# A change to a kernel

A Trainium2 kernel in Tile. Each change is traced through the code before it is run; then its result is given, and at the end why.

## The inputs

From the reference program:

~~~python
D_MODEL = 1024
BATCH = 1
SEQ = 256
DEPTH = 2
N_MIXERS = 2
HEAD_DIM = 64
N_MIX_HEADS = 12
W_MIX = N_MIX_HEADS * HEAD_DIM
N_MEM_HEADS = 4
W_MEM = N_MEM_HEADS * HEAD_DIM
N_MEM = 256
GMLP_CHUNK = 128
MOBA_BLOCK = 256
MOBA_TOPK = 3
MOBA_Q_BLOCK = 64
D_FF = int(math.ceil(8 * D_MODEL / 3 / 256) * 256)
ALPHA = (2.0 * DEPTH) ** 0.25
BETA = (8.0 * DEPTH) ** -0.25
LN_EPS = 1e-5
kernel_name = "hybrid_gmlp_moba_memxattn_deepnorm"
_drawn_inputs = setup_inputs
def setup_inputs(seed: int = 0) -> dict:
    key = jax.random.key(seed)
    ks = jax.random.split(key, 16)
    n_a = (DEPTH + 1) // 2
    n_b = DEPTH // 2
    D = D_MODEL
    nrm = jax.random.normal
    f32 = jnp.float32
    return {
        "x": nrm(ks[0], (BATCH, SEQ, D), f32),
        "mem": nrm(ks[1], (BATCH, N_MEM, D), f32),
        "a_w_in": nrm(ks[2], (n_a, D, 2 * W_MIX + W_MEM), f32) * D ** -0.5,
        "a_ln_v_g": 1.0 + 0.02 * nrm(ks[3], (n_a, W_MIX), f32),
        "a_ln_v_b": 0.02 * nrm(ks[4], (n_a, W_MIX), f32),
        "a_w_s": nrm(ks[5], (n_a, N_MIX_HEADS, GMLP_CHUNK, GMLP_CHUNK), f32) * GMLP_CHUNK ** -0.5,
        "a_b_s": 1.0 + 0.1 * nrm(ks[6], (n_a, N_MIX_HEADS, GMLP_CHUNK), f32),
        "b_w_in": nrm(ks[7], (n_b, D, 3 * W_MIX + W_MEM), f32) * D ** -0.5,
        "w_mem_kv": nrm(ks[8], (DEPTH, D, 2 * W_MEM), f32) * D ** -0.5,
        "w_mix_out": nrm(ks[9], (DEPTH, W_MIX + W_MEM, D), f32) * (W_MIX + W_MEM) ** -0.5 * BETA,
        "ln_mix_g": 1.0 + 0.02 * nrm(ks[10], (DEPTH, D), f32),
        "ln_mix_b": 0.02 * nrm(ks[11], (DEPTH, D), f32),
        "w_ffn_in": nrm(ks[12], (DEPTH, D, 2 * D_FF), f32) * D ** -0.5,
        "w_ffn_out": nrm(ks[13], (DEPTH, D_FF, D), f32) * D_FF ** -0.5 * BETA,
        "ln_ffn_g": 1.0 + 0.02 * nrm(ks[14], (DEPTH, D), f32),
        "ln_ffn_b": 0.02 * nrm(ks[15], (DEPTH, D), f32),
    }
def setup_inputs(seed=0):
    import zlib
    import numpy as np
    out = dict(_drawn_inputs(seed))
    spreads = {}
    factors = {'a_ln_v_g': 99.127, 'a_ln_v_b': 97.308, 'a_b_s': 9.893, 'mem': 3.043, 'w_mem_kv': 2.908}
    for name, (base, spread) in spreads.items():
        noise = np.random.default_rng([zlib.crc32(name.encode()), seed]).standard_normal(out[name].shape)
        drawn = base * np.exp(spread * noise) if base else spread * noise
        out[name] = __import__('jax').numpy.asarray(drawn.astype(out[name].dtype))
    for name, factor in factors.items():
        out[name] = (out[name] * factor).astype(out[name].dtype)
    return out
~~~

## The kernel

This version passes the check below. Parts that the changes do not touch are left out, as marked.

~~~python
import numpy as np
import concourse.bass as bass
import concourse.tile as tile
from concourse import mybir
from concourse.masks import make_identity
F32 = mybir.dt.float32
F32R = mybir.dt.float32r
BF16 = mybir.dt.bfloat16
AF = mybir.ActivationFunctionType
ALU = mybir.AluOpType
AX = mybir.AxisListType
PSUM = bass.MemoryType.PSUM
P = 128
D = 1024
T = 256
KT = D // P
W_MIX = 768
W_MEM = 256
# ... lines 19 to 24 stand in the diff
SPLIT_BUFS = 5
NFF = D_FF // 256
ALPHA = 4.0 ** 0.25
EPS = 1e-5
NEG = -1e30
def weight_units():
    u = [(f"v{i}", 2 * W_MIX) for i in range(4)]
    u += [(n, 2048) for n in ("qm0", "u0", "u1", "u2", "km0", "vm0")]
    u += [(f"o0_{i}", 2048) for i in range(4)]
    u += [("km1", 2048), ("vm1", 2048)]
    u += ffn_units(0, 1)
    u += [(f"bv{i}", 2 * W_MIX) for i in range(4)]
    u += [("qm1", 2048)]
    u += [(f"qk{i}", 2048) for i in range(6)]
    u += [(f"o1_{i}", 2048) for i in range(4)]
    u += ffn_units(1, 1)
    return u
def ffn_units(l, ahead):
    u = []
    for c in range(NFF):
        u += [(f"g{l}_{c}", 2048), (f"f{l}_{c}", 2048)]
        if c >= ahead and c <= NFF - 3:
            u += [(f"w{l}_{c - ahead}", 2048)]
    u += [(f"w{l}_{c}", 2048) for c in range(NFF - 3, NFF)]
# ... lines 49 to 55 left out
class Stream:
    def __init__(self, nc, rawp, splp, wflat, split, first):
        self.nc, self.rawp, self.splp, self.wflat, self.split = nc, rawp, splp, wflat, split
        self.units = weight_units()
        self.names = [n for n, _ in self.units]
        self.raw, self.hl = {}, {}
        self.loaded = self.split_u = first
        self.pos = 0
        self.finished = set()
        self.oldest = 0
    def unit_ap(self, name):
        off, n = OFFS[name]
        return self.wflat[off:off + P * n].rearrange("(p n) -> p n", p=P)
    def load_ahead(self):
        while self.loaded < len(self.units) and self.loaded < self.split_u + RAW_BUFS:
            name, n = self.units[self.loaded]
            raw = self.rawp.tile([P, 2048], F32, tag="raw", name=f"raw_{name}")
            self.nc.sync.dma_start(raw[:, :n], self.unit_ap(name))
            self.raw[name] = raw
            self.loaded += 1
    def piece(self):
        if self.split_u >= len(self.units) or self.split_u >= self.oldest + SPLIT_BUFS:
            return False
        self.load_ahead()
# ... lines 80 to 86 stand in the diff
        if self.pos == n:
            self.pos = 0
            self.split_u += 1
            self.load_ahead()
        return True
    def get(self, name):
        i = self.names.index(name)
        while self.split_u <= i:
            assert self.piece(), name
        return self.hl[name]
    def done(self, name):
        self.finished.add(name)
        while self.oldest < len(self.names) and self.names[self.oldest] in self.finished:
            self.oldest += 1
def build(nc, tc, ins, out):
    ET = mybir.EngineType
    with (
        tc.tile_pool(name="const", bufs=1) as const,
        tc.tile_pool(name="raw", bufs=RAW_BUFS) as rawp,
        tc.tile_pool(name="spl", bufs=SPLIT_BUFS) as splp,
        tc.tile_pool(name="act", bufs=1) as actp,
        tc.tile_pool(name="small", bufs=8) as small,
        tc.tile_pool(name="ps", bufs=4, space=PSUM) as ps,
        tc.manual_schedule(engines={ET.PE}),
    ):
        def split(hi, lo, src):
            nc.scalar.copy(hi, src)
            nc.vector.tensor_sub(lo, src, hi.bitcast(F32))
        def acc_tile(name):
            return ps.tile([P, 512], F32, tag="acc", name=name)
        def mm_tile(name):
            return ps.tile([P, 512], F32, tag="mm", name=name)
        def work_tile(name):
            return actp.tile([P, 512], F32, tag="work", name=name, bufs=10)
        def sm(name, n=1):
            return small.tile([P, n], F32, tag=f"sm{n}", name=name)
        def bcast_row(row, n):
            return row.rearrange("(o n) -> o n", o=1).to_broadcast([P, n])
        def flat(s):
            return s.rearrange("p a b -> p (a b)") if len(s.shape) == 3 else s
        stream = Stream(nc, rawp, splp, ins["w"], split, first=4)
        def mm(o, lhsT, rhs, start, stop):
            nc.tensor.matmul(o, lhsT, rhs, start=start, stop=stop)
        va = [[acc_tile(f"va{tt}{h}") for h in range(2)] for tt in range(2)]
        xT = actp.tile([P, 2, KT, T], F32R, tag="xT", name="x0T")
        xraw = actp.tile([P, 2, D], F32, tag="gb", name="x0raw").rearrange("p a (k t) -> p (a k) t", t=T)
        warm = const.tile([P, P], BF16, name="warm")
        nc.vector.memset(warm, 0.0)
        mhalf = const.tile([P, 1], F32, name="mhalf")
        nc.vector.memset(mhalf, -0.5)
        wt = mm_tile("warmup")
        for i in range(WARM):
            nc.tensor.matmul(wt[:, :P], warm, warm, start=True, stop=True)
        ident = const.tile([P, P], F32, name="ident")
# ... lines 141 to 151 stand in the diff
            hl = splp.tile([P, 2, 2048], F32R, tag="spl", name=f"spl_v{i}")
            vws.append(hl)
            for k in range(2):
                kk = 2 * i + k
                nc.sync.dma_start(xraw[:, kk, :], ins["xT"][kk * P:(kk + 1) * P, :])
                nh = 2 if kk == 0 else 1
                cuts = [(k * W_MIX + h * W_MIX // nh, k * W_MIX + (h + 1) * W_MIX // nh) for h in range(nh)]
                for c0, c1 in cuts:
                    nc.sync.dma_start(raw[:, c0:c1], stream.unit_ap(f"v{i}")[:, c0:c1])
                split(xT[:, 0, kk, :], xT[:, 1, kk, :], xraw[:, kk, :])
                for c0, c1 in cuts:
                    split(hl[:, 0, c0:c1], hl[:, 1, c0:c1], raw[:, c0:c1])
                w = hl[:, :, :2 * W_MIX].rearrange("p s (k c) -> p s k c", k=2)
                for h in range(2):
                    for n, (a, b) in enumerate(PASSES):
                        for tt in range(2):
                            mm(va[tt][h][:, :384], xT[:, a, kk, tt * P:(tt + 1) * P], w[:, b, k, h * 384:(h + 1) * 384],
                               kk == 0 and n == 0, kk == KT - 1 and n == 2)
            stream.done(f"v{i}")
        def x_of(t):
            return lambda s, k: t[:, s, k, :]
        def ws_proj(pst, w, xs, cols=(0, 1)):
            wv = w.rearrange("p s (k c) -> p s k c", k=KT)
# ... lines 175 to 181 stand in the diff
                mm(pst, xs(a)[:, tt * P:(tt + 1) * P], wsl(b), first and n == 0, last and n == 2)
# ... lines 183 to 210 stand in the diff
                sl = slice(tt * P, (tt + 1) * P)
                split(xT_new[:, 0, 4 * h:4 * h + 4, sl], xT_new[:, 1, 4 * h:4 * h + 4, sl],
                      pt.rearrange("p (k t) -> p k t", k=4))
        def load_gb(l, which):
            t = actp.tile([P, 2, D], F32, tag="gb", name=f"gb{l}{which}")
            nc.sync.dma_start(t[:, 0, :], bcast_row(ins[f"ln_{which}_g"][l, :], D))
            nc.sync.dma_start(t[:, 1, :], bcast_row(ins[f"ln_{which}_b"][l, :], D))
            return t
        class Softmax:
            def __init__(self, s, parts, nm):
                self.p, self.parts = work_tile(f"p{nm}"), parts
                self.z = sm(f"z{nm}", 2)
                m = sm(f"m{nm}", 2)
                if len({hi - lo for lo, hi in parts}) == 1:
                    nc.vector.tensor_reduce(m, s.rearrange("p (n k) -> p n k", n=len(parts)), AX.X, ALU.max, negate=True)
                else:
                    for i, (lo, hi) in enumerate(parts):
                        nc.vector.tensor_reduce(m[:, i:i + 1], s[:, lo:hi], AX.X, ALU.max, negate=True)
                for i, (lo, hi) in enumerate(parts):
                    nc.scalar.activation(self.p[:, lo:hi], s[:, lo:hi], AF.Exp, bias=m[:, i:i + 1], accum_out=self.z[:, i:i + 1])
            def normalise(self):
# ... lines 232 to 256 stand in the diff
            for pair in range(2):
                o = mm_tile(f"pvm{nm}{pair}")
                for k in range(2):
                    for j in range(2):
                        h = 2 * pair + j
                        mm(o[HD * j:HD * j + HD, :T], vm[:, k, h * HD:(h + 1) * HD], pts[h][:, k * 256:(k + 1) * 256],
                           k == 0, k == 1)
                split(mix[6 + pair][:, 0, :], mix[6 + pair][:, 1, :], o[:, :T])
        def mem_v(name, memx):
            w = stream.get(name)
            wv = w.rearrange("p s (k c) -> p s k c", k=KT)
            t = mm_tile(f"p{name}").rearrange("p (t c) -> p t c", t=2)
            sb = actp.tile([P, 2, W_MEM], F32, tag="vm", name=f"s{name}")
# ... lines 270 to 290 stand in the diff
                    for h in range(2):
                        mm(acc[h], lhs(a), rhs(b, h * 512, h * 512 + 512), first and a == 0 and b == 0, last and a == 1)
        def closing(acc, terms, ln):
            for p, (c0, c1) in enumerate(PIECES):
                for i, (lhs, rhs) in enumerate(terms):
                    for a in range(2):
                        for b in range(2 - a):
                            mm(acc[c0 // 512][:, c0 % 512:c0 % 512 + c1 - c0], lhs(a), rhs(b, c0, c1),
                               False, i == len(terms) - 1 and a == 1)
                ln.piece(p)
        class OutProj:
            def __init__(self, l, mix, nm):
                self.l, self.mix, self.nm = l, mix, nm
                self.acc = [[acc_tile(f"op{nm}{tt}{h}") for h in range(2)] for tt in range(2)]
            def term(self, tt, k):
                def rhs(b, c0, c1):
                    w = stream.get(f"o{self.l}_{k // 2}").rearrange("p s (k c) -> p s k c", k=2)
                    return w[:, b, k % 2, c0:c1]
                return lambda a: self.mix[k][:, a, tt * P:(tt + 1) * P], rhs
            def step(self, tt, ks, first=False):
                for i, k in enumerate(ks):
                    acc_mms(self.acc[tt], *self.term(tt, k), first and i == 0, False)
            def close(self, tt, ks, xres, gb):
                ln = LayerNorm(tt, xres, self.acc[tt], self.nm)
                closing(self.acc[tt], [self.term(tt, k) for k in ks], ln)
                if tt == 1:
                    for i in range(4):
                        stream.done(f"o{self.l}_{i}")
                ln.finish(gb)
        class Ffn:
            def __init__(self, l, xs, xres, nm):
                self.l, self.xs, self.xres, self.nm = l, xs, xres, nm
                self.hts, self.acc = {}, None
            def alloc(self):
                self.acc = [[acc_tile(f"fo{self.nm}{tt}{h}") for h in range(2)] for tt in range(2)]
            def ht_tile(self, c):
                if c not in self.hts:
                    self.hts[c] = actp.tile([P, 2, 512], F32R, tag="hm", name=f"ht{self.nm}{c}", bufs=4).rearrange(
                        "p s (k t) -> p s k t", k=2)
                return self.hts[c]
            def chunk_in(self, c):
                l, nm = self.l, self.nm
                pg = mm_tile(f"pg{nm}{c}").rearrange("p (j t) -> p j t", j=2)
                ws_proj(pg, stream.get(f"g{l}_{c}"), self.xs)
                stream.done(f"g{l}_{c}")
                sg = work_tile(f"sg{nm}{c}")
                nc.scalar.activation(sg, flat(pg), AF.Silu)
                pu = mm_tile(f"pu{nm}{c}").rearrange("p (j t) -> p j t", j=2)
                ws_proj(pu, stream.get(f"f{l}_{c}"), self.xs)
                stream.done(f"f{l}_{c}")
# ... lines 341 to 343 left out
                split(ht[:, 0], ht[:, 1], src)
            def chunk_in_tm(self, c, tt, pt, part):
                name = f"{'gf'[part]}{self.l}_{c}"
                w = stream.get(name).rearrange("p s (k c) -> p s k c", k=KT)
                for k in range(KT):
                    ts_pass(pt[:, part * 256:part * 256 + 256], lambda a: self.xs(a, k), lambda b: w[:, b, k, :], tt,
                            k == 0, k == KT - 1)
                if tt == 1:
                    stream.done(name)
                if part == 0:
                    return None
                sg = work_tile(f"sg{self.nm}{c}{tt}")
                nc.scalar.activation(sg[:, :256], pt[:, :256], AF.Silu)
                nc.vector.tensor_mul(sg[:, :256], sg[:, :256], pt[:, 256:512])
                def finish():
                    ht = self.ht_tile(c)
                    tp = mm_tile(f"tp{self.nm}{c}{tt}")
                    for k in range(2):
                        nc.tensor.transpose(tp[:, k * P:(k + 1) * P], sg[:, k * P:(k + 1) * P], ident)
                    sl = slice(tt * P, (tt + 1) * P)
                    split(ht[:, 0, :, sl], ht[:, 1, :, sl], tp[:, :2 * P].rearrange("p (k t) -> p k t", k=2))
                return finish
            def term(self, c, k, tt):
                def rhs(b, c0, c1):
# ... lines 368 to 392 stand in the diff
            return memT[k // 2][:, s, k % 2, :]
        stream.get("qm0")
        gv = actp.tile([P, 2, D], F32, tag="gb", name="gv")[:, :, :W_MIX]
        nc.sync.dma_start(gv[:, 0, :], bcast_row(ins["a_ln_v_g"][0, :], W_MIX))
        nc.sync.dma_start(gv[:, 1, :], bcast_row(ins["a_ln_v_b"][0, :], W_MIX))
        mraws = []
        for i in range(4):
            mraw = work_tile(f"mraw{i}")
            nc.sync.dma_start(mraw.rearrange("p (k t) -> p k t", k=2),
                              ins["memT"][2 * i * P:(2 * i + 2) * P, :].rearrange("(k p) t -> p k t", p=P))
            mraws.append(mraw)
        wsT = actp.tile([P, 2, D], F32, tag="xres", name="wsT").rearrange("p a c -> p (a c)")[:, :12 * P]
        wsT = wsT.rearrange("p (g t) -> p g t", g=12)
        nc.sync.dma_start(wsT, ins["wsT"])
        nc.gpsimd.affine_select(
            out=wsT, in_=wsT, compare_op=ALU.is_ge, fill=0.0, base=0,
            pattern=[[0, 12], [1, P]], channel_multiplier=-1)
# ... lines 410 to 416 stand in the diff
            for tt in range(2):
                sl = slice(h * 384, (h + 1) * 384)
                nc.scalar.activation(vn[:, tt, sl], va[tt][h][:, :384], AF.Gelu_apprx_tanh)
                nc.vector.bn_stats(stv[tt][:, 6 * h:6 * h + 6], vn[:, tt, sl])
        uT = []
        for i in range(3):
            pu = mm_tile(f"pu{i}").rearrange("p (j t) -> p j t", j=2)
            ws_proj(pu, stream.get(f"u{i}"), xs)
            stream.done(f"u{i}")
            uT.append(work_tile(f"uT{i}"))
            nc.scalar.activation(uT[i], flat(pu), AF.Gelu_apprx_tanh)
        for j in range(4):
# ... lines 429 to 435 stand in the diff
            rs = sm(f"rsv{tt}")
            nc.vector.tensor_scalar_add(rs, mv[:, 1:2], EPS)
# ... lines 438 to 444 stand in the diff
                for c in range(2):
                    for g2 in range(2):
# ... lines 447 to 461 stand in the diff
        op = OutProj(0, mix, "a")
        op.step(0, [0, 1], first=True)
        xr = actp.tile([P, 2, D], F32, tag="xres", name="xres")
# ... lines 465 to 481 stand in the diff
        vm_part(1)
        ffn = Ffn(0, x_of(x1T), xres, "f")
        for c in range(NFF):
            ffn.chunk_in(c)
            if c == 1:
                ffn.alloc()
            if c == 4:
                gb = load_gb(0, "ffn")
# ... lines 490 to 503 stand in the diff
                            k == 0, k == KT - 1)
                if tt == 1 and k % 2:
# ... lines 506 to 546 stand in the diff
            return pts
        def att_pv(hp):
            o = mm_tile(f"pv{hp}")
            for j in range(2):
                h = 2 * hp + j
                rows = slice(j * HD, (j + 1) * HD)
                mm(o[rows, 0:256], vt[:, 0, h * HD:(h + 1) * HD], pTs[hp][j][:, 0:256], True, False)
# ... lines 554 to 588 stand in the diff
        op.step(1, [6], first=True)
        op.step(0, [3])
        op.close(0, [4, 5], xres, gb)
        op.step(1, [7, 0, 1, 2, 3])
        x3T = actp.tile([P, 2, KT, T], F32R, tag="xT", name="x3T")
        transpose_x(0, xres, x3T, "c")
        op.close(1, [4, 5], xres, gb)
        ffn = Ffn(1, x_of(x3T), xres, "g")
        pt = {}
        fin = []
        def tm(c, tt, part):
            if part == 0:
                pt[c, tt] = mm_tile(f"tm{c}{tt}")
            f = ffn.chunk_in_tm(c, tt, pt[c, tt], part)
            if f:
                fin.append(f)
        tm(0, 0, 0)
        tm(0, 0, 1)
        tm(1, 0, 0)
        transpose_x(1, xres, x3T, "c")
        tm(1, 0, 1)
        tm(0, 1, 0)
        fin.pop(0)()
        tm(0, 1, 1)
        fin.pop(0)()
        tm(1, 1, 0)
        fin.pop(0)()
        tm(1, 1, 1)
        ffn.alloc()
        ffn.chunk_out(0)
        fin.pop(0)()
        for c in range(2, NFF):
            ffn.chunk_in(c)
# ... lines 622 to 629 stand in the diff
def _pack(inp):
    a, b = inp["a_w_in"][0], inp["b_w_in"][0]
    kv, wo, fi, fo = inp["w_mem_kv"], inp["w_mix_out"], inp["w_ffn_in"], inp["w_ffn_out"]
    blk = {}
    for i in range(4):
        blk[f"v{i}"] = _cols(a, 2 * i, 2 * i + 2, W_MIX, 2 * W_MIX)
        blk[f"bv{i}"] = _cols(b, 2 * i, 2 * i + 2, 2 * W_MIX, 3 * W_MIX)
    blk["qm0"] = _cols(a, 0, KT, 2 * W_MIX, 2 * W_MIX + W_MEM)
    blk["qm1"] = _cols(b, 0, KT, 3 * W_MIX, 3 * W_MIX + W_MEM)
    for i in range(3):
        blk[f"u{i}"] = _cols(a, 0, KT, 256 * i, 256 * i + 256)
    for l in range(2):
        blk[f"km{l}"] = _cols(kv[l], 0, KT, 0, W_MEM)
        blk[f"vm{l}"] = _cols(kv[l], 0, KT, W_MEM, 2 * W_MEM)
        for i in range(4):
            blk[f"o{l}_{i}"] = _cols(wo[l], 2 * i, 2 * i + 2, 0, D)
        for c in range(NFF):
            blk[f"g{l}_{c}"] = _cols(fi[l], 0, KT, 256 * c, 256 * c + 256)
            blk[f"f{l}_{c}"] = _cols(fi[l], 0, KT, D_FF + 256 * c, D_FF + 256 * c + 256)
            blk[f"w{l}_{c}"] = _cols(fo[l], 2 * c, 2 * c + 2, 0, D)
    for i in range(6):
        q = b[:, 128 * i:128 * i + 128]
        k = b[:, W_MIX + 128 * i:W_MIX + 128 * i + 128]
        blk[f"qk{i}"] = _cols(np.concatenate([q, k], axis=1), 0, KT, 0, 256)
    flat = np.concatenate([blk[n].reshape(-1) for n, _ in weight_units()])
    return {
        "w": flat,
        "x": np.ascontiguousarray(inp["x"][0]),
        "xT": np.ascontiguousarray(inp["x"][0].T),
        "memT": np.ascontiguousarray(inp["mem"][0].T),
# ... lines 660 to 665 left out
def kernel(**inputs):
# ... lines 667 to 673 left out
    for n, a in arrays.items():
        feed[f"in_{n}"] = a
        aps[n] = nc.dram_tensor(f"in_{n}", a.shape, mybir.dt.from_np(a.dtype), kind="ExternalInput").ap()
    out = nc.dram_tensor("out_0", (T, D), F32, kind="ExternalOutput").ap()
# ... lines 678 to 680 left out
    return r.results[0]["out_0"].reshape(1, T, D)
~~~

## The check

Each version is built for the chip and then run in the instruction-level simulator with its race detector on. The run must end, and the outputs must be finite and agree with the reference within bounds. A version can fail by a data race, a semaphore race, a deadlock, NaN or inf, wrong values, a read of memory that it has not written, or a refusal by the build. The simulator fills memory that was never written with NaN and refuses most reads of bytes that still belong to an earlier tile. Tile gives a tile its slot at its first write; tiles of one tag take their slots in the order in which the code first writes them, while other ready work may be reordered; a deadlock over slots is found when the kernel is built.

## Change 1, to the kernel above

~~~diff
--- before.py
+++ after.py
@@ -19,6 +19,7 @@
 HD = 64
 D_FF = 2816
 PIECES = ((0, 512), (512, 1024))
+LAST_PIECES = ((0, 512), (512, 768), (768, 1024))
 PASSES = ((0, 0), (0, 1), (1, 0))
 WARM = 30
 RAW_BUFS = 3
@@ -80,7 +81,7 @@
         name, n = self.units[self.split_u]
         if self.pos == 0:
             self.hl[name] = self.splp.tile([P, 2, 2048], F32R, tag="spl", name=f"spl_{name}")
-        step = 1024 if n == 2048 else 768
+        step = 512
         hl, raw, c = self.hl[name], self.raw[name], self.pos
         self.split(hl[:, 0, c:c + step], hl[:, 1, c:c + step], raw[:, c:c + step])
         self.pos += step
@@ -141,11 +142,12 @@
         make_identity(nc, ident)
         identb = const.tile([P, P], BF16, name="identb")
         nc.gpsimd.tensor_copy(identb, ident)
-        maskb = const.tile([P, 2, P], BF16, name="maskb")
+        maskb = const.tile([P, 3, P], BF16, name="maskb")
         nc.gpsimd.memset(maskb, 0.0)
         nc.gpsimd.affine_select(
             out=maskb, in_=maskb, compare_op=ALU.is_ge, fill=NEG, base=0,
-            pattern=[[0, 2], [-1, P]], channel_multiplier=1)
+            pattern=[[0, 3], [-1, P]], channel_multiplier=1)
+        nc.gpsimd.memset(maskb[:, 1, :], 0.0)
         vws = []
         for i in range(4):
             raw = rawp.tile([P, 2048], F32, tag="raw", name=f"raw_v{i}")
@@ -175,7 +177,7 @@
             for j in cols:
                 for k in range(KT):
                     for n, (a, b) in enumerate(PASSES):
-                        mm(pst[:, j, :], wv[:, a, k, j * P:(j + 1) * P], xs(b, k),
+                        mm(pst[:, j % pst.shape[1], :], wv[:, a, k, j * P:(j + 1) * P], xs(b, k),
                            k == 0 and n == 0, k == KT - 1 and n == 2)
         def ts_pass(pst, xs, wsl, tt, first, last):
             for n, (a, b) in enumerate(PASSES):
@@ -183,28 +185,33 @@
         class LayerNorm:
             def __init__(self, tt, xres, acc, nm):
                 self.tt, self.r, self.acc, self.nm = tt, xres[tt], acc, nm
-                self.stats = sm(f"st{nm}{tt}", 6 * len(PIECES))
+                self.stats = sm(f"st{nm}{tt}", 18)
+                self.n = 0
             def piece(self, i):
                 c0, c1 = PIECES[i]
                 nc.vector.scalar_tensor_tensor(
                     self.r[:, c0:c1], self.r[:, c0:c1], ALPHA, self.acc[c0 // 512][:, c0 % 512:c0 % 512 + c1 - c0],
                     ALU.mult, ALU.add)
-                nc.vector.bn_stats(self.stats[:, 6 * i:6 * i + 6], self.r[:, c0:c1])
+                self.sums(c0, c1)
+            def sums(self, c0, c1):
+                nc.vector.bn_stats(self.stats[:, 6 * self.n:6 * self.n + 6], self.r[:, c0:c1])
+                self.n += 1
             def finish(self, gb, store=False):
                 r, tt = self.r, self.tt
                 mv = sm(f"mv{self.nm}{tt}", 2)
-                nc.vector.bn_aggr(mv, self.stats)
+                nc.vector.bn_aggr(mv, self.stats[:, :6 * self.n])
                 rs = sm(f"rs{self.nm}{tt}")
                 nc.vector.tensor_scalar_add(rs, mv[:, 1:2], EPS)
                 nc.gpsimd.tensor_tensor(rs, rs, mhalf, ALU.pow)
                 for sl in (slice(0, 512), slice(512, 1024)):
                     nc.vector.scalar_tensor_tensor(r[:, sl], r[:, sl], mv[:, 0:1], gb[:, 0, sl], ALU.subtract, ALU.mult)
-                for sl in (slice(0, 512), slice(512, 1024)):
+                for i, (c0, c1) in enumerate(LAST_PIECES if store else PIECES):
+                    sl = slice(c0, c1)
                     nc.vector.scalar_tensor_tensor(r[:, sl], r[:, sl], rs, gb[:, 1, sl], ALU.mult, ALU.add)
                     if store:
-                        nc.sync.dma_start(out[tt * P:(tt + 1) * P, sl], r[:, sl])
-        def transpose_x(tt, xres, xT_new, nm):
-            for h in range(2):
+                        (nc.scalar if i % 2 else nc.sync).dma_start(out[tt * P:(tt + 1) * P, sl], r[:, sl])
+        def transpose_x(tt, xres, xT_new, nm, hs=(0, 1)):
+            for h in hs:
                 pt = mm_tile(f"pt{nm}{tt}{h}")
                 for k in range(4):
                     nc.tensor.transpose(pt[:, k * P:(k + 1) * P], xres[tt][:, (4 * h + k) * P:(4 * h + k + 1) * P], ident)
@@ -232,25 +239,26 @@
                 nc.vector.reciprocal(self.z, self.z)
                 for i, (lo, hi) in enumerate(self.parts):
                     nc.vector.tensor_scalar_mul(self.p[:, lo:hi], self.p[:, lo:hi], self.z[:, i:i + 1])
-        def mem_scores(qm, km, nm):
+        def mem_scores(qa, k, nm, psum_tile):
+            ka, kl = k
             pr = []
             for h in range(4):
-                s = acc_tile(f"s{nm}{h}")
-                o = HD * (h % 2)
+                c, par = h // 2, h % 2
+                s = psum_tile[h](f"s{nm}{h}")
                 for q in range(2):
-                    mm(s[:, q * 256:(q + 1) * 256], qm[o:o + HD, h // 2, q * P:(q + 1) * P], km[o:o + HD, h // 2, :], True, True)
+                    score_mms(s[:, q * 256:(q + 1) * 256], qa[c][:, par, q * P:(q + 1) * P], ka[c][:, par, :], kl[:, c, :], par)
                 pr.append(Softmax(s, [(0, 256), (256, 512)], f"{nm}{h}"))
             return pr
-        def mem_transposes(pr, nm):
+        def mem_transposes(pr, nm, hs=range(4)):
             pts = []
-            for h in range(4):
+            for h in hs:
                 t = mm_tile(f"ptm{nm}{h}")
                 for q in range(2):
                     for k in range(2):
                         nc.tensor.transpose(t[:, k * 256 + q * P:k * 256 + (q + 1) * P],
                                             pr[h].p[:, q * 256 + k * P:q * 256 + (k + 1) * P], ident)
                 sb = work_tile(f"pTm{nm}{h}")
-                (nc.scalar.copy if h % 2 else nc.vector.tensor_copy)(sb, t)
+                nc.scalar.copy(sb, t)
                 pts.append(sb)
             return pts
         def mem_pv(pts, vm, mix, nm):
@@ -270,21 +278,47 @@
             def part(tt):
                 for k in range(KT):
                     ts_pass(t[:, tt, :], lambda a: memx(a, k), lambda b: wv[:, b, k, :], tt, k == 0, k == KT - 1)
-                nc.vector.tensor_copy(sb[:, tt, :], t[:, tt, :])
                 if tt == 1:
+                    nc.scalar.copy(sb, t)
                     stream.done(name)
                 return sb
             return part
-        def headsT(name, xs, tag, scale=None):
+        def rows(par):
+            return slice(HD * par, HD * par + HD), slice(HD - HD * par, 2 * HD - HD * par)
+        def stack_q(qa, t):
+            for par in range(2):
+                own, other = rows(par)
+                nc.scalar.mul(qa(par)[own], t[own], 0.125)
+                nc.vector.scalar_tensor_tensor(qa(par)[other], t[own], 0.125, qa(par)[own].bitcast(F32),
+                                               ALU.mult, ALU.subtract)
+        def stack_k(ka, kl, t):
+            for par in range(2):
+                own, other = rows(par)
+                nc.scalar.copy(ka(par)[own], t[own])
+                nc.scalar.copy(ka(par)[other], t[own])
+                nc.vector.tensor_sub(kl[own], t[own], ka(par)[own].bitcast(F32))
+        def score_mms(s, q, k, kl, par, start=True):
+            own, _ = rows(par)
+            mm(s, q, k, start, False)
+            mm(s, q[own], kl[own], False, True)
+        def proj_t(name, xs):
             t = mm_tile(f"h{name}").rearrange("p (j t) -> p j t", j=2)
             ws_proj(t, stream.get(name), xs)
             stream.done(name)
-            sb = actp.tile([P, 2, T], F32, tag=tag, name=f"hs{name}")
-            if scale is not None:
-                nc.scalar.mul(sb, t, scale)
-            else:
-                nc.vector.tensor_copy(sb, t)
-            return sb
+            return t
+        def mem_q(name, xs):
+            qa = [actp.tile([P, 2, T], F32R, tag=f"qm{c}", name=f"q{name}{c}") for c in range(2)]
+            t = proj_t(name, xs)
+            for c in range(2):
+                stack_q(lambda par: qa[c][:, par, :], t[:, c, :])
+            return qa
+        def mem_k(name, memx):
+            ka = [actp.tile([P, 2, T], F32R, tag=f"mix{6 + c}", name=f"k{name}{c}") for c in range(2)]
+            kl = actp.tile([P, 2, T], F32R, tag="km", name=f"kl{name}")
+            t = proj_t(name, memx)
+            for c in range(2):
+                stack_k(lambda par: ka[c][:, par, :], kl[:, c, :], t[:, c, :])
+            return ka, kl
         def acc_mms(acc, lhs, rhs, first, last):
             for a in range(2):
                 for b in range(2 - a):
@@ -368,25 +402,37 @@
                     w = stream.get(f"w{self.l}_{c}").rearrange("p s (k c) -> p s k c", k=2)
                     return w[:, b, k, c0:c1]
                 return lambda a: self.hts[c][:, a, k, tt * P:(tt + 1) * P], rhs
-            def chunk_out(self, c):
+            def chunk_out(self, c, last=False):
                 for tt in range(2):
                     for k in range(2):
-                        acc_mms(self.acc[tt], *self.term(c, k, tt), c == 0 and k == 0, False)
+                        acc_mms(self.acc[tt], *self.term(c, k, tt), c == 0 and k == 0, last and tt == 1 and k == 1)
                 stream.done(f"w{self.l}_{c}")
-            def end(self, gb, mid, store):
-                for tt in range(2):
-                    for c in range(NFF - 3, NFF - 1):
-                        for k in range(2):
-                            acc_mms(self.acc[tt], *self.term(c, k, tt), False, False)
-                        if tt == 1:
-                            stream.done(f"w{self.l}_{c}")
-                    if tt == 1 and mid:
-                        mid()
-                    ln = LayerNorm(tt, self.xres, self.acc[tt], self.nm)
-                    closing(self.acc[tt], [self.term(NFF - 1, k, tt) for k in range(2)], ln)
+            def end_tile(self, tt, mid=None):
+                for c in range(NFF - 3, NFF - 1):
+                    for k in range(2):
+                        acc_mms(self.acc[tt], *self.term(c, k, tt), False, False)
                     if tt == 1:
-                        stream.done(f"w{self.l}_{NFF - 1}")
-                    ln.finish(gb, store)
+                        stream.done(f"w{self.l}_{c}")
+                if mid:
+                    mid()
+                ln = LayerNorm(tt, self.xres, self.acc[tt], self.nm)
+                closing(self.acc[tt], [self.term(NFF - 1, k, tt) for k in range(2)], ln)
+                if tt == 1:
+                    stream.done(f"w{self.l}_{NFF - 1}")
+                return ln
+            def last_tile(self, tt):
+                ln = LayerNorm(tt, self.xres, self.acc[tt], self.nm)
+                for h, (c0, c1) in enumerate(PIECES):
+                    nc.vector.scalar_tensor_tensor(ln.r[:, c0:c1], ln.r[:, c0:c1], ALPHA, self.acc[tt][h], ALU.mult, ALU.add)
+                terms = [self.term(c, k, tt) for c in range(NFF - 3, NFF) for k in range(2)]
+                for c0, c1 in LAST_PIECES:
+                    t = mm_tile(f"last{c0}")[:, :c1 - c0]
+                    for i, (lhs, rhs) in enumerate(terms):
+                        for n, (a, b) in enumerate(PASSES):
+                            mm(t, lhs(a), rhs(b, c0, c1), i == 0 and n == 0, i == len(terms) - 1 and n == 2)
+                    nc.vector.tensor_add(ln.r[:, c0:c1], ln.r[:, c0:c1], t)
+                    ln.sums(c0, c1)
+                return ln
         xs = x_of(xT)
         memT = []
         def memx(s, k):
@@ -410,7 +456,7 @@
         bsB = actp.tile([P, 6, P], F32, tag="bsB", name="bsB")
         for j in range(2):
             nc.sync.dma_start(bsB[j * HD:(j + 1) * HD, :, :], ins["bs"][j:j + 1, :, :].to_broadcast([HD, 6, P]))
-        qm = headsT("qm0", xs, "qm", scale=0.125)
+        qm = mem_q("qm0", xs)
         vn = actp.tile([P, 2, W_MIX], F32, tag="vbig", name="vn")
         stv = [sm(f"stv{tt}", 12) for tt in range(2)]
         for h in range(2):
@@ -429,7 +475,7 @@
             t = actp.tile([P, 2, 512], F32R, tag="hm", name=f"memT{j}", bufs=4)
             split(t[:, 0, :], t[:, 1, :], mraws[j])
             memT.append(t.rearrange("p s (k t) -> p s k t", k=2))
-        km = headsT("km0", memx, "km")
+        km = mem_k("km0", memx)
         for tt in range(2):
             mv = sm(f"mvv{tt}", 2)
             nc.vector.bn_aggr(mv, stv[tt])
@@ -438,7 +484,7 @@
             nc.gpsimd.tensor_tensor(rs, rs, mhalf, ALU.pow)
             nc.vector.scalar_tensor_tensor(vn[:, tt, :], vn[:, tt, :], mv[:, 0:1], gv[:, 0, :], ALU.subtract, ALU.mult)
             nc.vector.scalar_tensor_tensor(vn[:, tt, :], vn[:, tt, :], rs, gv[:, 1, :], ALU.mult, ALU.add)
-        mix = [actp.tile([P, 2, T], F32R, tag=f"mix{k}", name=f"mix0_{k}") for k in range(KT)]
+        mix = [actp.tile([P, 2, T], F32R, tag=f"mix{k}", name=f"mix0_{k}") for k in range(6)]
         for jj in range(3):
             sv = acc_tile(f"sv{jj}").rearrange("p (j c t) -> p j c t", j=2, c=2)
             for j in range(2):
@@ -447,15 +493,16 @@
                         g = 2 * (2 * jj + j) + g2
                         mm(sv[g2 * HD:(g2 + 1) * HD, j, c, :], vn[:, c, g * HD:(g + 1) * HD], wsT[:, g, :], True, True)
             wk = work_tile(f"gt{jj}").rearrange("p (j c t) -> p j c t", j=2, c=2)
-            for c in range(2):
-                nc.vector.tensor_add(wk[:, :, c, :], sv[:, :, c, :], bsB[:, 2 * jj:2 * jj + 2, :])
+            bias = bsB[:, 2 * jj:2 * jj + 2, :].rearrange("p (j o) t -> p j o t", o=1).to_broadcast([P, 2, 2, P])
+            nc.vector.tensor_add(wk, sv, bias)
+            wf = wk.rearrange("p j c t -> p (j c t)")
+            nc.vector.tensor_mul(wf, wf, uT[jj])
             for j in range(2):
-                wf = wk[:, j, :, :].rearrange("p c t -> p (c t)")
-                nc.vector.tensor_mul(wf, wf, uT[jj][:, j * T:(j + 1) * T])
-                split(mix[2 * jj + j][:, 0, :], mix[2 * jj + j][:, 1, :], wf)
+                split(mix[2 * jj + j][:, 0, :], mix[2 * jj + j][:, 1, :], wf[:, j * T:(j + 1) * T])
         vm_part = mem_v("vm0", memx)
         vm = vm_part(0)
-        pr = mem_scores(qm, km, "m0")
+        pr = mem_scores(qm, km, "m0", (acc_tile, acc_tile, mm_tile, mm_tile))
+        mix += [actp.tile([P, 2, T], F32R, tag=f"mix{k}", name=f"mix0_{k}") for k in range(6, KT)]
         vm_part(1)
         for p in pr:
             p.normalise()
@@ -465,17 +512,18 @@
         xres = [xr[:, tt, :] for tt in range(2)]
         for tt in range(2):
             nc.sync.dma_start(xres[tt], ins["x"][tt * P:(tt + 1) * P, :])
+        gb = load_gb(0, "mix")
+        op.step(0, [2, 3, 4])
         pts = mem_transposes(pr, "0")
-        op.step(0, [2, 3])
+        op.step(0, [5])
         mem_pv(pts, vm, mix, "0")
-        gb = load_gb(0, "mix")
-        op.step(0, [4, 5])
+        op.step(1, [0], first=True)
         op.close(0, [6, 7], xres, gb)
         x1T = actp.tile([P, 2, KT, T], F32R, tag="xT", name="x1T")
-        op.step(1, range(0, 6), first=True)
+        op.step(1, range(1, 6))
         op.close(1, [6, 7], xres, gb)
         transpose_x(0, xres, x1T, "a")
-        km1 = headsT("km1", memx, "km")
+        km1 = mem_k("km1", memx)
         vm_part = mem_v("vm1", memx)
         vm1 = vm_part(0)
         transpose_x(1, xres, x1T, "a")
@@ -490,14 +538,17 @@
             if 1 <= c <= NFF - 3:
                 ffn.chunk_out(c - 1)
         x2T = actp.tile([P, 2, KT, T], F32R, tag="xT", name="x2T")
-        ffn.end(gb, lambda: transpose_x(0, xres, x2T, "b"), False)
+        ffn.end_tile(0).finish(gb)
+        ffn.end_tile(1, lambda: transpose_x(0, xres, x2T, "b")).finish(gb)
         xs = x_of(x2T)
         vt = actp.tile([P, 2, W_MIX], F32, tag="vbig", name="vt")
         for tt in range(2):
             acc = [acc_tile(f"bv{tt}{h}") for h in range(2)]
             for k in range(KT):
-                if tt == 0 and k == 6:
-                    transpose_x(1, xres, x2T, "b")
+                if tt == 0 and k == 7:
+                    transpose_x(1, xres, x2T, "b", (0,))
+                if tt == 1 and k == 0:
+                    transpose_x(1, xres, x2T, "b", (1,))
                 w = stream.get(f"bv{k // 2}")[:, :, :2 * W_MIX].rearrange("p s (k c) -> p s k c", k=2)
                 for h in range(2):
                     ts_pass(acc[h][:, :384], lambda a: xs(a, k), lambda b: w[:, b, k % 2, h * 384:(h + 1) * 384], tt,
@@ -506,41 +557,42 @@
                     stream.done(f"bv{k // 2}")
             for h in range(2):
                 (nc.scalar.copy if h else nc.vector.tensor_copy)(vt[:, tt, h * 384:(h + 1) * 384], acc[h][:, :384])
-        qm = headsT("qm1", xs, "qm", scale=0.125)
-        mix = [actp.tile([P, 2, T], F32R, tag=f"mix{k}", name=f"mix1_{k}") for k in range(KT)]
+        qm = mem_q("qm1", xs)
+        mix = [actp.tile([P, 2, T], F32R, tag=f"mix{k}", name=f"mix1_{k}") for k in range(6)]
         qks, prs, pTs = {}, {}, {}
         def qk_half(hp, j):
+            t = (acc_tile if j else mm_tile)(f"qk{hp}{j}")[:, :T].rearrange("p (j t) -> p j t", j=1)
+            ws_proj(t, stream.get(f"qk{hp}"), xs, (j,))
+            t = t[:, 0, :]
             if j == 0:
-                qks[hp] = (mm_tile(f"qk{hp}").rearrange("p (j t) -> p j t", j=2),
-                           work_tile(f"qks{hp}").rearrange("p (j t) -> p j t", j=2))
-            t, sb = qks[hp]
-            ws_proj(t, stream.get(f"qk{hp}"), xs, (j,))
-            if j == 0:
-                nc.scalar.mul(sb[:, 0, :], t[:, 0, :], 0.125)
+                st = actp.tile([P, 2, 512], F32R, tag="hm", name=f"qks{hp}", bufs=4).rearrange("p a (b t) -> p a b t", b=2)
+                kl = actp.tile([P, 2, T], F32R, tag="km", name=f"kl{hp}")[:, 0, :]
+                qks[hp] = st, kl
+                stack_q(lambda par: st[:, 0, par, :], t)
             else:
-                nc.vector.tensor_copy(sb[:, 1, :], t[:, 1, :])
                 stream.done(f"qk{hp}")
+                st, kl = qks[hp]
+                stack_k(lambda par: st[:, 1, par, :], kl, t)
         def scores(hp):
-            sb = qks[hp][1]
+            st, kl = qks[hp]
             ss = []
-            for j in range(2):
-                s = acc_tile(f"s{hp}{j}")
-                o = HD * j
-                q = sb[o:o + HD, 0, :]
-                k = sb[o:o + HD, 1, :]
-                mm(s[:, :256], identb, maskb.rearrange("p a b -> p (a b)"), True, False)
+            for par in range(2):
+                s = acc_tile(f"s{hp}{par}")
+                own, _ = rows(par)
+                q, k = st[:, 0, par, :], st[:, 1, par, :]
+                mm(s[:, :384], identb, maskb.rearrange("p a b -> p (a b)"), True, False)
                 mm(s[:, 0:128], q[:, 0:128], k[:, 0:128], False, False)
-                mm(s[:, 128:256], q[:, 128:256], k[:, 128:256], False, True)
-                mm(s[:, 256:384], q[:, 128:256], k[:, 0:128], True, True)
+                mm(s[:, 0:128], q[own, 0:128], kl[own, 0:128], False, False)
+                mm(s[:, 128:384], q[:, 128:256], k, False, False)
+                mm(s[:, 128:384], q[own, 128:256], kl[own], False, True)
                 ss.append(s)
             return [Softmax(s, [(0, 128), (128, 384)], f"b{hp}{j}") for j, s in enumerate(ss)]
         def att_t(hp):
             pts = []
             for j in range(2):
                 t = mm_tile(f"pt{hp}{j}")
-                nc.tensor.transpose(t[:, 0:128], prs[hp][j].p[:, 0:128], ident)
-                nc.tensor.transpose(t[:, 128:256], prs[hp][j].p[:, 256:384], ident)
-                nc.tensor.transpose(t[:, 256:384], prs[hp][j].p[:, 128:256], ident)
+                for c in range(3):
+                    nc.tensor.transpose(t[:, c * P:(c + 1) * P], prs[hp][j].p[:, c * P:(c + 1) * P], ident)
                 sb = work_tile(f"pT{hp}{j}")
                 (nc.scalar.copy if j else nc.vector.tensor_copy)(sb[:, :384], t[:, :384])
                 pts.append(sb)
@@ -554,35 +606,38 @@
                 mm(o[rows, 128:256], vt[:, 1, h * HD:(h + 1) * HD], pTs[hp][j][:, 256:384], False, True)
             split(mix[hp][:, 0, :], mix[hp][:, 1, :], o[:, :256])
         for i in range(6):
+            qk_half(i, 0)
             if i >= 2:
                 pTs[i - 2] = att_t(i - 2)
             if i >= 1:
                 prs[i - 1] = scores(i - 1)
-            qk_half(i, 0)
+            if i == 1:
+                for p in pr_mem:
+                    p.normalise()
             for p in prs.get(i - 1, []):
                 p.normalise()
+            qk_half(i, 1)
             if i == 0:
-                pr_mem = mem_scores(qm, km1, "m1")
+                pr_mem = mem_scores(qm, km1, "m1", (acc_tile, acc_tile, mm_tile, mm_tile))
+                mix += [actp.tile([P, 2, T], F32R, tag=f"mix{k}", name=f"mix1_{k}") for k in range(6, KT)]
+            if i == 1:
+                pts = mem_transposes(pr_mem, "1", (0, 1))
             if i >= 2:
                 att_pv(i - 2)
             if i == 2:
+                pts += mem_transposes(pr_mem, "1", (2, 3))
                 gb = load_gb(1, "mix")
-            if i == 0:
-                for p in pr_mem:
-                    p.normalise()
-            if i == 1:
-                pts = mem_transposes(pr_mem, "1")
-            qk_half(i, 1)
-            if i == 2:
+            if i == 3:
                 mem_pv(pts, vm1, mix, "1")
+        op = OutProj(1, mix, "c")
+        op.step(0, [6, 7], first=True)
         pTs[4] = att_t(4)
         prs[5] = scores(5)
-        op = OutProj(1, mix, "c")
-        op.step(0, [6, 7], first=True)
         for p in prs[5]:
             p.normalise()
+        op.step(0, [0])
         att_pv(4)
-        op.step(0, [0, 1])
+        op.step(0, [1])
         pTs[5] = att_t(5)
         op.step(0, [2])
         att_pv(5)
@@ -622,8 +677,9 @@
             if c == 4:
                 gb = load_gb(1, "ffn")
             if c <= NFF - 3:
-                ffn.chunk_out(c - 1)
-        ffn.end(gb, None, True)
+                ffn.chunk_out(c - 1, last=(c == NFF - 3))
+        ffn.end_tile(0).finish(gb, store=True)
+        ffn.last_tile(1).finish(gb, store=True)
 def _cols(w, k0, k1, c0, c1):
     n = k1 - k0
     return w[k0 * P:k1 * P, c0:c1].reshape(n, P, c1 - c0).transpose(1, 0, 2).reshape(P, -1)
~~~

### Trace

1. Hunks in order.
 - `LAST_PIECES` is new; stream pieces become 512 columns.
 - `maskb` grows to [P,3,P], with its middle block cleared.
 - `ws_proj` indexes `j % pst.shape[1]`.
 - `LayerNorm` stats become 18 wide (tag `sm18`), with a counter; stores split over two queues; `transpose_x` gains `hs`.
 - `mem_scores` takes stacked operands and mixes acc and mm banks.
 - `mem_q`/`mem_k` replace `headsT`, with tags `qm0`, `qm1`, `mix6`, `mix7`, `km`.
 - `end` splits into `end_tile` and `last_tile`.
 - The gate adds a broadcast bias.
 - The output projection and attention loop are reordered. Pair scores use `hm` and `km` tiles and a new column order.

2. Stream pieces. A 2048 unit takes c=0,512,1024,1536; a 1536 unit takes three. `pos == n` is reached exactly, so every column read later is written.

3. Mask and columns. `maskb` blocks are causal, zero, causal. Columns 0:128 hold q0k0. `mm(s[:, 128:384], q[:, 128:256], k, ...)` puts q1k0 at 128:256 and q1k1 at 256:384. Softmax parts (0,128),(128,384) match, and `att_t` transposes blocks 0,1,2 in place, so block 2 meets `vt[:, 1]` as printed. The first matmul starts all 384 columns, so the later ones accumulate. The new order is consistent.

4. Stacked operands. For par=1, own is 64:128 and other 0:64. `qa[own]` is high(q/8), `qa[other]` is q/8 minus high, and `ka` holds high(k) in both halves. K=128 gives qhi·khi + qlo·khi; `q[own]` with `kl[own]` adds qhi·klo. Both halves are written before the matmul. Does the subtraction have two SBUF inputs in different quadrants? No: `t[own]` is PSUM and `qa(par)[own]` is SBUF. ScalarE and VectorE, not GpSimd, touch PSUM here.

5. Memory score bank. Query tile q=1 starts in columns 256:512 of the bank that holds q=0's result. The Trainium skill's PSUM page says a starting matmul clears has-written bits over the bank, not data; q=0's group is already complete. Its values stand.

6. Tag `km`, one slot. `kl` of km1 is read by `mem_scores(qm, km1, "m1", ...)`, while `kl0` is first written in `qk_half(0, 1)`, earlier in the code. Is this a cycle? The VectorE write of `kl0` waits for the m1 matmuls. On PE those follow only qk00 and qk01 projections, and need qm1, km1 and psum slots. Acc holds qk01 plus two m1 tiles after the bv copies leave; mm holds qk00 plus two. None needs `kl0`; `scores(0)` reads it only at i=1. Ready work can pass the held subtraction, so there is no cycle. For hp=1, `scores(0)` precedes `qk_half(1, 1)`; hp=5 repeats that.

7. Tags `mix6`/`mix7`. The km0 tiles are read by m0 before `mix0_6` is first written in `mem_pv`. The km1 tiles are written after `op.close(1, [6, 7])` and read at i=0; `mix1_6` is written at i=3. The order closes both reuses.

8. Work and acc slots. At i=2 work holds four pm (two freed at i=1), pTm0,1 and the pair tiles; at i=3 it peaks at pTm0-3, pT1's two, then pb2's two with pb1 freed: within 10. At the tail, opc00, opc01, s50 and s51 fill four acc slots; s5 leaves before opc10 is written. No cycle.

9. Last tile. At c=8 `chunk_out(7, last=True)` closes acc[1] with chunks 0..7. `last_tile` folds that in, then adds chunks 8,9,10 over widths 512,256,256. The stats fill 18 columns; other norms read `:12`. Unequal lengths go to `bn_aggr`; the Trainium skill does not say how it weighs them, and nothing printed contradicts weighting by counts.

10. Transposes of x2T. Half 0 of tt=1 is written at tt=0,k=7, and half 1 before tt=1,k=0. tt=1's k=0..7 therefore finds both halves. The gate's broadcast bias has shape [P,2,2,P], equal to `wk` and `sv`.

11. SBUF bytes per partition; the big tags nearly fill memory.
 - raw 3×8192=24576; spl 5×16384=81920; sum 106496.
 - xT 16384, gb 8192, xres 8192: 139264.
 - work 10×2048: 159744. hm 4×4096: 176128. mix 8×2048: 192512.
 - vm 2048, km 2048: 196608. qm0+qm1 4096: 200704.
 - vbig 6144: 206848. bsB 3072: 209920.
 - const: warm 256, mhalf 32, ident 512, identb 256, maskb 768 = 1824: 211744.

12. The small pool has eight slots per tag: sm1, sm2, sm12 (still used by `stv`) and the new sm18. Tiles are padded to 32 bytes per partition, so slots take 32, 32, 64 and 96 bytes: 256+256+512+768=1792. Total 213536. The Trainium skill's SBUF page leaves about 208 KiB, 212992 bytes, after the descriptor scratch. The total is over by 544. Counting only the two `stv` tiles of sm12 that exist still gives 213152, over by 160.

13. Is the old version consistent with this sum? It had qm 2048 less, maskb 256 less and no sm18: 213536−3072=210464, which fits. The second query tile, the third mask block and sm18 spend more than the 2528 bytes that were free. Without padding the new total would be about 212772 and just fit, so the finding rests on the 32-byte padding and the exact carveout.

14. Weighing. Orders, slots, banks and values all close; the riskiest of them, the single `km` slot, is closed by the PE order in step 6. The space sum exceeds the limit by a few hundred bytes under the stated padding, and it would be met first, while pools are placed. The forecast is a build refusal for lack of SBUF, with real doubt because the margin is tiny.

Verdict before the run: the build refuses it (chance of passing: 45 in 100).

### Result

The version was refused by the build.

~~~text
ValueError: Not enough space for pool "small" with 1.75 kb per partition, max_allocated=0 in MemoryType.SB. There was 1.0625 kb per partition left
  Pool allocated at kernel.py:109
  line 735, in kernel: build(nc, tc, aps, out)
  line 105, in build: tc.tile_pool(name="const", bufs=1) as const,
~~~

## Trying a fix

Steps 11 to 13 found this. Tags `sm1`, `sm2`, `sm12` and `sm18` make 1792 bytes, the message's 1.75 kb. The message leaves 1.0625 kb, or 1088 bytes, so 704 are missing. A repair must free that much; the wide statistics tags need only two buffers.

~~~diff
--- before.py
+++ after.py
@@ -121,5 +121,5 @@
             return actp.tile([P, 512], F32, tag="work", name=name, bufs=10)
         def sm(name, n=1):
-            return small.tile([P, n], F32, tag=f"sm{n}", name=name)
+            return small.tile([P, n], F32, tag=f"sm{n}", name=name, bufs=8 if n <= 2 else 2)
         def bcast_row(row, n):
             return row.rearrange("(o n) -> o n", o=1).to_broadcast([P, n])
~~~

`small` now takes 256+256+128+192 = 832 bytes of the 1088 left. Only the two `stv` tiles use `sm12`. Each LayerNorm reads its `sm18` tile in `bn_aggr` before a later one is first written in code order, so two slots close no cycle. What remains is a fault that the refusal hid: the single `km` slot with its late readers, the broadcast bias, or the half-row operands. The orders and slot counts recounted there hold, so a pass is likelier. Chance of passing: 80 in 100.

The patched version passed the check.

The run confirms that the build accepts the pool and that the check passes with two slots for each wide tag; the patched version was not run on a chip. The refusal hid no further fault that the check finds. The patch cures the fault for the check and keeps every part of the change. What it gives up is slack: a third statistics tile of one width now waits for an earlier one. The code shows no other place to mend.

## Why change 1 failed

The rule is the message's: a pool must fit the bytes left when it is placed. A tag costs its padded width times its slots, however few tiles of it exist; this follows from the code and agrees with the figure reported. Before the change the LayerNorm statistics shared their width, and so their tag, with `stv`, and the slimmer query tile and mask left 3392 bytes for a pool of 1024.

On a chip. The build refuses this version, so no program exists and nothing reaches a chip.

The trace in hindsight. Steps 11 and 12 decided it: the sum over all pools and the eight slots per tag.

Step 12, "The total is over by 544": the true shortage is 704. Step 13, "the 2528 bytes that were free": the message's figures give 1088+2304−1024=2368, against a growth of 2048+256+768=3072. Both are out by the same 160 bytes, which the message does not explain; the usable total or a left-out line may account for them.

The message settles two doubts: all eight slots of `sm12` are counted, and the 32-byte padding is too, since an unpadded pool of 1056 bytes would have fitted. The patched version's pass bears out the orders and values that steps 2 to 10 closed, as the patch changes only the number of statistics slots.

To carry over. When a change adds a tag of a new width to a pool with a large `bufs`, multiply its padded size by the slots and set it, with every other growth in the change, against the bytes that the old version left free.
